# A change to a kernel

A Trainium2 kernel in Tile for eight cores. Each change is traced through the code before it is run; then its result is given, and at the end why.

## The inputs

From the reference program:

~~~python
D_MODEL = 1024
BATCH = 1
SEQ = 256
DEPTH = 2
HEAD_DIM = 64
N_BRANCH = 4
ROPE_THETA = 500000.0
PARTIAL_ROT = HEAD_DIM // 4
Q_BLOCK = 128
NORM_EPS = 1e-6
DSA_HEADS = 4
IDX_HEADS = 8
IDX_DIM = 32
IDX_ROT = IDX_DIM // 4
DSA_TOPK_MAX = 256
SB_HEADS = 4
MOBA_HEADS = 4
MOBA_BLOCK = 256
MOBA_TOPK = 3
MOBA_Q_BLOCK = 64
MLA_HEADS = 4
MLA_Q_RANK = 256
MLA_KV_RANK = 128
MLA_NOPE = 64
MLA_ROPE = 32
MLA_V = 64
BRANCH_WIDTH = 4 * HEAD_DIM
D_FF = 4 * D_MODEL
IN_WIDTHS = (
    DSA_HEADS * HEAD_DIM, DSA_HEADS * HEAD_DIM, DSA_HEADS * HEAD_DIM,
    IDX_HEADS * IDX_DIM, IDX_DIM, IDX_HEADS,
    SB_HEADS * HEAD_DIM, SB_HEADS * HEAD_DIM, SB_HEADS * HEAD_DIM,
    MOBA_HEADS * HEAD_DIM, MOBA_HEADS * HEAD_DIM, MOBA_HEADS * HEAD_DIM,
    MLA_Q_RANK, MLA_KV_RANK, MLA_ROPE,
    N_BRANCH * D_MODEL,
)
N_IN = sum(IN_WIDTHS)
kernel_name = 'hybrid_gated_sparse_sb_moba_mla'
_drawn_inputs = setup_float32
def setup_float32(seed: int = 0) -> dict:
    key = jax.random.key(0)
    ks = jax.random.split(key, 14)
    f32 = jnp.float32
    def nrm(k, shape, scale):
        return jax.random.normal(k, shape, f32) * scale
    return {
        'x': nrm(ks[0], (BATCH, SEQ, D_MODEL), 1.0),
        'norm_mix': 1.0 + nrm(ks[1], (DEPTH, D_MODEL), 0.05),
        'w_in': nrm(ks[2], (DEPTH, D_MODEL, N_IN), D_MODEL ** -0.5),
        'b_gate': nrm(ks[3], (DEPTH, N_BRANCH, D_MODEL), 0.1),
        'mla_q_norm': 1.0 + nrm(ks[4], (DEPTH, MLA_Q_RANK), 0.05),
        'mla_kv_norm': 1.0 + nrm(ks[5], (DEPTH, MLA_KV_RANK), 0.05),
        'w_uq': nrm(ks[6], (DEPTH, MLA_Q_RANK, MLA_HEADS * (MLA_NOPE + MLA_ROPE)), MLA_Q_RANK ** -0.5),
        'w_ukv': nrm(ks[7], (DEPTH, MLA_KV_RANK, MLA_HEADS * (MLA_NOPE + MLA_V)), MLA_KV_RANK ** -0.5),
        'w_branch': nrm(ks[8], (DEPTH, N_BRANCH, BRANCH_WIDTH, D_MODEL), BRANCH_WIDTH ** -0.5),
        'w_out': nrm(ks[9], (DEPTH, D_MODEL, D_MODEL), D_MODEL ** -0.5),
        'norm_mlp': 1.0 + nrm(ks[10], (DEPTH, D_MODEL), 0.05),
        'w_up': nrm(ks[11], (DEPTH, D_MODEL, D_FF), D_MODEL ** -0.5),
        'w_down': nrm(ks[12], (DEPTH, D_FF, D_MODEL), D_FF ** -0.5),
        'norm_final': 1.0 + nrm(ks[13], (D_MODEL,), 0.05),
    }
def setup_float32(seed=0):
    import zlib
    import numpy as np
    out = dict(_drawn_inputs(seed))
    spreads = {}
    factors = {'mla_q_norm': 8.0, 'mla_kv_norm': 4.388}
    for name, (base, spread) in spreads.items():
        noise = np.random.default_rng([zlib.crc32(name.encode()), seed]).standard_normal(out[name].shape)
        drawn = base * np.exp(spread * noise) if base else spread * noise
        out[name] = jnp.asarray(drawn.astype(out[name].dtype))
    for name, factor in factors.items():
        out[name] = (out[name] * factor).astype(out[name].dtype)
    return out
def setup_inputs():
    return {k: jnp.asarray(v).astype(jnp.bfloat16) for k, v in setup_float32(0).items()}
~~~

## The kernel

This version passes the check below. Parts that the changes do not touch are left out, as marked.

~~~python
import ml_dtypes
import numpy as np
import concourse.bass as bass
from concourse import mybir
F32 = mybir.dt.float32
F16 = mybir.dt.float16
I32 = mybir.dt.int32
BF = mybir.dt.bfloat16
ACT = mybir.ActivationFunctionType
ALU = mybir.AluOpType
AX = mybir.AxisListType
CORES = ("core_a", "core_b", "hbm")
GROUPS = [list(range(8))]
S, D = 256, 1024
EPS = 1e-6
NEG = -1e30
REPL = -3e38
def input_shard_spec():
    return {
        "w_branch": (None, None, None, CORES),
        "b_gate": (None, None, CORES),
        "w_out": (None, None, CORES),
        "w_up": (None, None, CORES),
        "w_down": (None, CORES, None),
    }
def _tables():
    pos = np.arange(S, dtype=np.float32)[:, None]
    def cs(n):
        inv = (1.0 / (np.float32(500000.0) ** (np.arange(0, n, 2, dtype=np.float32) / np.float32(n)))).astype(np.float32)
        ang = (pos * inv[None, :]).astype(np.float32)
        c, s = np.cos(ang), np.sin(ang)
        return np.concatenate([c, c, s, -s], axis=1)
    return np.concatenate([cs(16), cs(8), cs(32)], axis=1).astype(np.float32)
def _masks():
    s = np.arange(S)
    causal = np.where(s[None, :] <= s[:, None], 0.0, NEG)
    past = np.where(s[None, :] < s[:, None], 0.0, NEG)
    return np.stack([causal, past], axis=1).astype(ml_dtypes.bfloat16)
def kernel(tc, ins, outs):
# ... lines 40 to 51 left out
    BR = (2, 1, 3, 0)
    SYNC = mybir.DependencyInfo(mybir.DependencyClass.Sync, mybir.DependencyReason.DATA)
    with (
        tc.sbuf_pool(name="const", bufs=1) as cp,
        tc.sbuf_pool(name="wts", bufs=1) as wp,
        tc.sbuf_pool(name="work", bufs=1) as sp,
        tc.sbuf_pool(name="comm", bufs=1) as mp,
        tc.psum_pool(name="psr", bufs=3) as ppr,
        tc.psum_pool(name="psk", bufs=2) as ppk,
        tc.psum_pool(name="psq", bufs=1) as ppq,
        tc.psum_pool(name="psg", bufs=2) as ppg,
        tc.manual_schedule(
            engines={mybir.EngineType.PE, mybir.EngineType.Activation, mybir.EngineType.DVE, mybir.EngineType.Pool, mybir.EngineType.SP}
        ),
    ):
        def ps(shape, dt=F32):
            return ppr.tile(shape, dt, name="ps", tag="ps")
        def ps_k():
            return ppk.tile([128, 512], F32, name="psw", tag="psw")
        def ps_q():
            return ppq.tile([128, 512], F32, name="psq", tag="psq")
        def ps_g():
            return ppg.tile([128, 2, 256], F32, name="psg", tag="psg")
        def ts(eng, out, in0, s1, s2=None, op0=ALU.mult, op1=ALU.bypass):
            if s2 is None and eng is nc.gpsimd and op0 == ALU.mult:
                return eng.tensor_scalar(out=out, in0=in0, scalar1=s1, scalar2=1.0, op0=ALU.mult, op1=ALU.mult)
            if s2 is None:
                return eng.tensor_scalar(out=out, in0=in0, scalar1=s1, scalar2=None, op0=op0)
            return eng.tensor_scalar(out=out, in0=in0, scalar1=s1, scalar2=s2, op0=op0, op1=op1)
        def tt(eng, out, a, b, op=ALU.mult):
            return eng.tensor_tensor(out=out, in0=a, in1=b, op=op)
        W = []
        for l in range(2):
            W.append({
                "wa": wp.tile([128, 8, 1288], BF, name=f"wa{l}"),
                "uq": wp.tile([128, 2, 96], BF, name=f"uq{l}"),
                "ukv": wp.tile([128, 128], BF, name=f"ukv{l}"),
                "wg": wp.tile([128, 8, 4, 128], BF, name=f"wg{l}"),
                "wb": wp.tile([128, 2, 4, 128], BF, name=f"wb{l}"),
                "wo": wp.tile([128, 8, 128], BF, name=f"wo{l}"),
                "wu": wp.tile([128, 8, 512], BF, name=f"wu{l}"),
                "wd": wp.tile([128, 4, 1024], BF, name=f"wd{l}"),
            })
        def dma(o, i):
            return lambda: nc.sync.dma_start(out=o, in_=i)
        def issue(loads, after=None):
            for f in loads:
                d = f()
                if after is not None:
                    tc.add_manual_dep(d.ins, after.ins.name, SYNC, reason="load after")
# ... lines 102 to 105 left out
            def three(col, bases):
                return [
                    dma(wa[:, :, col + 64 * i:col + 64 * i + 64], wi[:, :, bass.ds(sh * 64 + base, 64)])
                    for i, base in enumerate(bases)
                ]
# ... lines 111 to 121 left out
        def gate_loads(l):
            wi = ins["w_in"][l].rearrange("(k p) c -> p k c", p=128)
            return [dma(W[l]["wg"][:, :, n, :], wi[:, :, bass.ds(scid + (3016 + 1024 * n), 128)]) for n in BR]
        def proj_loads(l):
            w = W[l]
            return [
                dma(w["wb"][64 * (b % 2):64 * (b % 2) + 64, b // 2, :, :],
                    ins["w_branch"][l][BR[b]].rearrange("(h p) c -> p h c", p=64))
                for b in range(4)
            ] + [
                dma(w["wo"][:, 4 * i:4 * i + 4, :], ins["w_out"][l].rearrange("(k p) c -> p k c", p=128)[:, 4 * i:4 * i + 4, :])
                for i in range(2)
            ]
        def mlp_loads(l):
            w = W[l]
            wu = ins["w_up"][l].rearrange("(k p) c -> p k c", p=128)
            wd = ins["w_down"][l].rearrange("(k p) c -> p k c", p=128)
            return [dma(w["wu"][:, 2 * i:2 * i + 2, :], wu[:, 2 * i:2 * i + 2, :]) for i in range(4)] + [
                dma(w["wd"][:, i:i + 1, :], wd[:, i:i + 1, :]) for i in range(4)
            ]
        x_nat = sp.tile([128, 2, D], BF, name="x_nat", tag="big2")
        grow = cp.tile([48, 128], BF, name="grow")
        growm = cp.tile([16, 128], BF, name="growm")
        tabk = cp.tile([128, 2, 112], F32, name="tabk")
        tabq = cp.tile([128, 112], F32, name="tabq")
        maskb = cp.tile([128, 2, 256], BF, name="maskb")
        x_own = cp.tile([128, 2, 128], BF, name="x_own")
        A, G, P, M = attn_loads(0), gate_loads(0), proj_loads(0), mlp_loads(0)
# ... lines 150 to 154 left out
        onesf = cp.tile([128, 128], F32, name="onesf")
        nc.vector.memset(onesf[:], 1.0)
        act0 = cp.tile([128, 1], F32, name="act0")
# ... lines 158 to 179 left out
        later = {
            "proj": M[0:4],
            "mrg": M[4:5],
            "wo": M[5:7],
            "up": M[7:8] + L1[0:4],
# ... lines 185 to 189 left out
        onesb = cp.tile([128, 512], BF, name="onesb")
        nc.vector.memset(onesb[:], 1.0)
        wide1 = cp.tile([128, 1152], BF, name="wide1")
        identf = cp.tile([128, 128], F32, name="identf")
        nc.gpsimd.memset(identf[:], 1.0)
        nc.gpsimd.affine_select(
            out=identf[:], in_=identf[:], compare_op=ALU.is_equal, fill=0.0, base=0, pattern=[[-1, 128]], channel_multiplier=1
        )
        nc.gpsimd.memset(wide1[:], 1.0)
        eps8 = cp.tile([128, 1], F32, name="eps8")
        nc.gpsimd.memset(eps8[:], EPS / 8)
        mhalf = cp.tile([128, 3], F32, name="mhalf")
        nc.gpsimd.memset(mhalf[:], -0.5)
        zeros = cp.tile([128, 256], F32, name="zeros")
        nc.gpsimd.memset(zeros[:], 0.0)
        cum = cp.tile([128, 257], F32, name="cum")
        nc.gpsimd.memset(cum[:, 256:257], 1.0)
        ident16 = cp.tile([128, 128], F16, name="ident16")
        identb = cp.tile([128, 128], BF, name="identb")
# ... lines 209 to 211 left out
        def warm(n):
            pw = ps_g()
            for _ in range(n):
                nc.tensor.matmul(pw[:].rearrange("p a b -> p (a b)"), lhsT=onesb[:, 0:128], rhs=onesb[:], start=True, stop=True)
# ... lines 216 to 218 left out
        reg0 = cp.tile([128, 1], F32, name="reg0")
# ... lines 220 to 223 left out
        gmix = cp.tile([128, 16], F32, name="gmix")
        nc.vector.tensor_copy(out=gmix[:], in_=pgm)
        ss0 = cp.tile([128, 2], F32, name="ss0")
        xsq = sp.tile([128, D], BF, name="xsq")
        def square_x(t):
            nc.scalar.activation(out=xsq[:], in_=x_nat[:, t, :], func=ACT.Square, accum_out=ss0[:, t:t + 1])
        for t in range(2):
            square_x(t)
        h0 = mp.tile([128, 2, 8, 128], F16, name="xg_0")
        for k in range(8):
# ... lines 234 to 237 left out
            if k in (4, 7):
                nc.scalar.mul(out=h0[:, :, k, :], in_=ptv, mul=gmix[:, k:k + 1])
            else:
                ts(nc.vector, h0[:, :, k, :], ptv, gmix[:, k:k + 1])
        gf = cp.tile([128, 48], F32, name="gf")
        bgh = cp.tile([128, 8], F32, name="bgh")
        gown = cp.tile([128, 4], F32, name="gown")
        ghalf = cp.tile([128, 2], F32, name="ghalf")
        gq = cp.tile([128, 4], F32, name="gq")
        def setup_gains():
            pgr = ps_q()[:, 0:24].bitcast(BF)
            nc.tensor.transpose(pgr[:, 0:38], grow[0:38, :], identb[0:38, 0:38])
            nc.scalar.copy(out=gf[:, 0:38], in_=pgr[:, 0:38])
            nc.scalar.mul(out=gq[:], in_=gf[:, 32:36], mul=96.0 ** -0.5)
            ts(nc.gpsimd, bgh[:], gf[:, 24:32], 0.5)
        def setup_gains_late():
            nc.vector.tensor_copy(out=gown[:, 0:1], in_=gf[:, bass.ds(vpid, 1)])
            nc.vector.tensor_copy(out=gown[:, 1:2], in_=gf[:, bass.ds(vpid + 8, 1)])
            nc.vector.tensor_copy(out=gown[:, 2:3], in_=gmix[:, bass.ds(vpid + 8, 1)])
            nc.vector.tensor_copy(out=gown[:, 3:4], in_=gf[:, bass.ds(vpid + 16, 1)])
            ts(nc.vector, ghalf[:], gown[:, 0:2], 0.5)
        def rsqrt(v, n, name):
            y = sp.tile([128, 3], F32, name=name)
            tt(nc.gpsimd, y[:, 0:n], v, mhalf[:, 0:n], ALU.pow)
            return y
        def rope_ops(dst, src, C, Sn, shape, n, name, eng=nc.vector):
            a = sp.tile([128] + shape + [2 * n], F32, name=name + "_a")
            b = sp.tile([128] + shape + [2 * n], F32, name=name + "_b")
            return [
                lambda: tt(eng, a[:], src, C),
                lambda: tt(eng, b[:], src, Sn),
                lambda: tt(eng, dst[..., 0:n], a[..., 0:n], b[..., n:2 * n], ALU.add),
                lambda: tt(eng, dst[..., n:2 * n], a[..., n:2 * n], b[..., 0:n], ALU.add),
            ]
        def run(*lists):
            for i in range(max(len(x) for x in lists)):
                for x in lists:
                    if i < len(x):
                        x[i]()
# ... lines 277 to 279 left out
            def ik(t):
                for k in range(8):
                    nc.tensor.matmul(
                        f["p_ik"][:, t, :], lhsT=hT[:, t, k, :], rhs=wa[:, k, 256:288], start=(k == 0), stop=(k == 7)
                    )
            def ck(t):
                for k in range(8):
                    nc.tensor.matmul(
                        f["p_ck"][:, 128 * t:128 * t + 128], lhsT=wa[:, k, 552:680], rhs=hT[:, t, k, :], start=(k == 0), stop=(k == 7)
                    )
            def ck_all(k0, k1):
                for k in range(k0, k1):
                    nc.tensor.matmul(
                        f["p_ck"].rearrange("p (h q) -> p h q", h=2), lhsT=wa[:, k, 552:680], rhs=hT[:, :, k, :],
                        start=(k == 0), stop=(k == 7)
                    )
            def key(t, k0=0, k1=8):
                if "pk" not in f:
                    f["pk"] = ps_k()[:, 0:448].rearrange("p (t c) -> p t c", t=2)
                for k in range(k0, k1):
                    nc.tensor.matmul(
                        f["pk"][:, t, :], lhsT=hT[:, t, k, :], rhs=wa[:, k, 680:904], start=(k == 0), stop=(k == 7)
                    )
            f.update(ik=ik, ck=ck, ck_all=ck_all, key=key)
            return f
        def layer(l, hT, xres, cc, sems, dst, ss, f):
            w = W[l]
            wa, wg = w["wa"], w["wg"]
            last = l == 1
            def send(outt, src, i, **pat):
                inc = cc.remote_dma_broadcast_einops(outt, src, remote_sem=sems[i], **pat)
                cc.wait_inc(sems[i], inc, acquire=[outt])
            def hq(k):
                return hT[:].rearrange("p h k q -> p (h k q)")[:, k * 128:k * 128 + 1152][:, bass.ds(tr, 128)]
            def hall(k):
                return hT[:, :, k, :]
            def v2(ap):
                return ap.rearrange("p (h q) -> p h q", h=2)
# ... lines 318 to 321 left out
            ik16 = sp.tile([128, 2, 4, 32], F16, name="ik16")
            ra = sp.tile([128, 2, 8], F32, name="rik_a")
            rb_ = sp.tile([128, 2, 8], F32, name="rik_b")
            tt(nc.vector, ra[:], p_ik[:, :, 0:8], tabk[:, :, 32:40])
            tt(nc.vector, rb_[:], p_ik[:, :, 0:8], tabk[:, :, 40:48])
            nc.scalar.copy(out=ik16[:, :, :, 8:32], in_=p_ik[:, :, None, 8:32].to_broadcast([128, 2, 4, 24]))
            tt(nc.vector, ik16[:, :, :, 0:4], ra[:, :, None, 0:4].to_broadcast([128, 2, 4, 4]),
               rb_[:, :, None, 4:8].to_broadcast([128, 2, 4, 4]), ALU.add)
            tt(nc.vector, ik16[:, :, :, 4:8], ra[:, :, None, 4:8].to_broadcast([128, 2, 4, 4]),
               rb_[:, :, None, 0:4].to_broadcast([128, 2, 4, 4]), ALU.add)
            vx = sp.tile([128, 3], F32, name="vx")
            if l == 0:
                ts(nc.gpsimd, vx[:, 0:2], ss[:], 1.0 / D, EPS, ALU.mult, ALU.add)
            else:
                nc.vector.tensor_reduce(out=vx[:, 0:2], in_=ss[:, :, :, 0], axis=AX.X, op=ALU.add)
            rs = rsqrt(vx[:, 0:2], 2, "rs")
            p_q1 = ps_k()
            for k in range(8):
                nc.tensor.matmul(p_q1[:, 0:296], lhsT=hq(k), rhs=wa[:, k, 0:296], start=(k == 0), stop=(k == 7))
            iq16 = sp.tile([128, 8, 32], F16, name="iq16")
            iq3 = p_q1[:, 0:256].rearrange("p (h c) -> p h c", c=32)
            riq = rope_ops(iq16[:, :, 0:8], iq3[:, :, 0:8], tabq[:, None, 32:40].to_broadcast([128, 8, 8]),
                           tabq[:, None, 40:48].to_broadcast([128, 8, 8]), [8], 4, "riq")
            run(riq[0:2])
            nc.scalar.copy(out=iq16[:, :, 8:32], in_=iq3[:, :, 8:32])
            iw = sp.tile([128, 8], F32, name="iw")
            nc.scalar.copy(out=iw[:], in_=p_q1[:, 288:296])
            dgr = sp.tile([128, 2, 128], F16, name="dgr_rb")
            ts(nc.vector, dgr[:, 0, :], ident16[:], rs[:, 0:1])
            run(riq[2:4])
            ts(nc.vector, dgr[:, 1, :], ident16[:], rs[:, 1:2])
            p_q2 = ps_q()
            def latent_q(j):
                for k in range(8):
                    nc.tensor.matmul(
                        p_q2[:, 128 * j:128 * j + 128], lhsT=wa[:, k, 296 + 128 * j:424 + 128 * j], rhs=hq(k), start=(k == 0), stop=(k == 7)
                    )
            if l == 1:
                f["ck"](1)
            else:
                warm(2)
            iT = sp.tile([128, 4, 128], F16, name="iT")
            ikT = iT[:, 2:4, :].rearrange("p a b -> p (a b)")
            ptiq = ps([128, 2, 128], F16)
            for j in range(2):
                nc.tensor.transpose(ptiq[:, j, :], iq16[:, 4 * j:4 * j + 4, :].rearrange("p a b -> p (a b)"), ident16[:])
            nc.scalar.copy(out=iT[:, 0:2, :], in_=ptiq[:])
            ptik = ps([128, 2, 128])
            for t in range(2):
                nc.tensor.matmul(
                    ptik[:, t, :], lhsT=ik16[:, t, :, :].rearrange("p a b -> p (a b)"), rhs=dgr[:, t, :], start=True, stop=True
                )
            if l == 1:
                latent_q(0)
            dg = sp.tile([128, 8, 128], F16, name="dg")
            def diag(eng, *heads):
                for hh in heads:
                    ts(eng, dg[:, hh, :], ident16[:], iw[:, hh:hh + 1])
            diag(nc.gpsimd, 6, 3, 7)
            diag(nc.vector, 0, 4)
            nc.vector.tensor_copy(out=iT[:, 2:4, :], in_=ptik[:])
            diag(nc.vector, 1, 5, 2)
            cT = sp.tile([128, 256], F32, name="cT")
            sqc = sp.tile([128, 4, 128], BF, name="sqc")
            cTs = sp.tile([128, 2, 256], BF, name="cTs")
            qTs = sp.tile([128, 2, 256], BF, name="qTs")
            def split(o, i):
                nc.gpsimd.tensor_copy(out=o[:, 0, :], in_=i)
                tt(nc.gpsimd, o[:, 1, :], i, o[:, 0, :], ALU.subtract)
            def latent_k():
                nc.scalar.mul(out=cT[:], in_=p_ck, mul=gf[:, 36 + l:37 + l])
                nc.scalar.activation(out=sqc[:, 0:2, :].rearrange("p a b -> p (a b)"), in_=p_ck, func=ACT.Square, scale=2.0 ** 0.5)
                split(cTs, cT[:])
            if l == 1:
                latent_k()
            rel = sp.tile([128, 8, 256], F16, name="rel", tag="big1")
            psc = [ps([128, 2, 256]) for _ in range(3)] + [ps_g()]
            for j in range(2):
                for g in range(4):
                    nc.tensor.matmul(
                        psc[g][:, j, :], lhsT=iT[32 * g:32 * g + 32, j, :], rhs=ikT[32 * g:32 * g + 32, :], start=True, stop=True
                    )
            for g in range(4):
                if g % 2 == 0:
                    nc.scalar.activation(out=rel[:, 2 * g:2 * g + 2, :], in_=psc[g][:], func=ACT.Relu)
                else:
                    ts(nc.vector, rel[:, 2 * g:2 * g + 2, :], psc[g][:], 0.0, op0=ALU.max)
            if l == 1:
                latent_q(1)
            else:
                f["ck_all"](0, 4)
            p_sc = ps_k()[:, 0:256]
            nc.tensor.matmul(p_sc, lhsT=identb[:], rhs=maskC, start=True, stop=False)
            for g in range(4):
                for j in range(2):
                    nc.tensor.matmul(
                        p_sc, lhsT=dg[:, 4 * j + g, :], rhs=rel[:, 2 * g + j, :], start=False, stop=(g == 3 and j == 1)
                    )
            if l == 0:
                setup_gains()
                f["ck_all"](4, 8)
                latent_q(0)
                latent_q(1)
                latent_k()
            nc.vector.tensor_copy(out=rs[:, 2:3], in_=rs[:, bass.ds(vhalf, 1)])
            nc.vector.tensor_copy(out=vx[:, 2:3], in_=vx[:, bass.ds(vhalf, 1)])
            tks = sp.tile([128, 2, 32], F32, name="tks")
            rq8 = sp.tile([128, 1], F32, name="rq8")
            tqs = sp.tile([128, 32], F32, name="tqs")
            fills = [lambda t=t: ts(nc.vector, tks[:, t, :], tabk[:, t, 0:32], rs[:, t:t + 1]) for t in range(2)] + [
                lambda: ts(nc.vector, rq8[:], rs[:, 2:3], 0.125),
                lambda: ts(nc.vector, tqs[:], tabq[:, 0:32], rq8[:, 0:1]),
            ]
            nc.scalar.activation(
                out=sqc[:, 2:4, :].rearrange("p a b -> p (a b)"), in_=p_q2[:, 0:256], func=ACT.Square
            )
            wk = sp.tile([128, 256], F32, name="wk")
            m8 = sp.tile([128, 8, 8], F32, name="m8")
            tks_ = []
            for i in range(8):
                src = p_sc if i == 0 else wk[:]
                tks_.append(lambda i=i, src=src: nc.vector.max(out=m8[:, i, :], in_=src))
                tks_.append(lambda i=i, src=src: nc.vector.match_replace(
                    out=wk[:], in_to_replace=m8[:, i, :], in_values=src, imm_value=REPL))
            def tk(*fill):
                tks_.pop(0)()
                for f in fill:
                    f()
            if l == 0:
                f["key"](0)
            p_st = ps([128, 4])
            for t in range(2):
                nc.tensor.matmul(p_st[:, t:t + 1], lhsT=sqc[:, t, :], rhs=onesb[:, 0:1], start=True, stop=True)
            for j in range(2):
                nc.tensor.matmul(p_st[:, 2:3], lhsT=sqc[:, 2 + j, :], rhs=onesb[:, 0:1], start=(j == 0), stop=(j == 1))
            vn = sp.tile([128, 3], F32, name="vn")
            st = sp.tile([128, 3], F32, name="st")
            nc.scalar.mul(out=st[:], in_=p_st[:, 0:3], mul=1.0 / 256)
            evx = sp.tile([128, 3], F32, name="evx")
            ts(nc.gpsimd, evx[:], vx[:], EPS)
            tt(nc.gpsimd, vn[:], evx[:], st[:], ALU.add)
            rn = rsqrt(vn[:], 3, "rn")
            qT = sp.tile([128, 2, 128], F32, name="qT")
            for j in range(2):
                nc.scalar.mul(out=qT[:, j, :], in_=p_q2[:, 128 * j:128 * j + 128], mul=gq[:, 2 * l + j:2 * l + j + 1])
            split(qTs, qT[:].rearrange("p a b -> p (a b)"))
            if l == 1:
                f["key"](0, 2, 8)
            f["key"](1)
            pk = f["pk"]
            for k in range(8):
                nc.tensor.matmul(p_q2[:, 256:448], lhsT=hq(k), rhs=wa[:, k, 1096:1288], start=(k == 0), stop=(k == 7))
            kk16 = sp.tile([128, 2, 192], F16, name="kk16")
            krs = sp.tile([128, 2, 32], F32, name="krs")
            qq16 = sp.tile([128, 192], F16, name="qq16")
            def kview(ap):
                return ap.rearrange("p t (h c) -> p t h c", c=64)[:, :, :, 0:16]
            kvq = sp.tile([128, 3, 160], F32, name="kvq")
            kq = kvq[:, :, 64:160]
            rk = rope_ops(kview(kk16[:, :, 0:128]), kview(pk[:, :, 32:160]),
                          tks[:, :, None, 0:16].to_broadcast([128, 2, 2, 16]), tks[:, :, None, 16:32].to_broadcast([128, 2, 2, 16]),
                          [2, 2], 8, "rk")
            rq = rope_ops(qq16[:, 0:128].rearrange("p (h c) -> p h c", c=64)[:, :, 0:16],
                          p_q2[:, 256:384].rearrange("p (h c) -> p h c", c=64)[:, :, 0:16],
                          tqs[:, None, 0:16].to_broadcast([128, 2, 16]), tqs[:, None, 16:32].to_broadcast([128, 2, 16]), [2], 8, "rq_")
            for i in range(5 if l == 1 else 8):
                tk(*fills[i:i + 1])
            for t in range(2):
                nc.scalar.mul(out=krs[:, t, :], in_=pk[:, t, 0:32], mul=rs[:, t:t + 1])
            run(rk[0:2])
            for t in range(2):
                nc.scalar.mul(out=kk16[:, t, :], in_=pk[:, t, 32:224], mul=rs[:, t:t + 1])
# ... lines 494 to 497 left out
            while tks_:
                tk()
            run(rope_ops(kq[:, 0:2, 64:96], krs[:], tabk[:, :, 48:80], tabk[:, :, 80:112], [2], 16, "rkr", nc.gpsimd))
            p_kv = ps([128, 2, 128])
            for t in range(2):
# ... lines 503 to 508 left out
            for j in range(2):
                for i in range(2):
                    nc.tensor.matmul(
                        p_qu[:], lhsT=qTs[:, i, 128 * j:128 * j + 128], rhs=w["uq"][:, j, :], start=(j == 0 and i == 0), stop=(j == 1 and i == 1)
                    )
            qrs = sp.tile([128, 32], F32, name="qrs")
            nc.scalar.mul(out=qrs[:], in_=p_qu[:, 64:96], mul=rn[:, 2:3])
            run(rope_ops(kq[:, 2, 64:96], qrs[:], tabq[:, 48:80], tabq[:, 80:112], [], 16, "rqr", nc.gpsimd))
            nc.scalar.mul(out=kq[:, 2, 0:64], in_=p_qu[:, 0:64], mul=rn[:, 2:3])
            for t in range(2):
                nc.scalar.mul(out=kvq[:, t, 0:128], in_=p_kv[:, t, :], mul=rn[:, t:t + 1])
            vd16 = sp.tile([128, 2, 64], F16, name="vd16")
            nc.gpsimd.tensor_copy(out=vd16[:], in_=kvq[:, 0:2, 0:64])
            pgs = []
            p_v = ps_k()[:, 0:384].rearrange("p (t c) -> p t c", t=2)
            def values(t, k0=0, k1=8):
                for k in range(k0, k1):
                    nc.tensor.matmul(
                        p_v[:, t, :], lhsT=hT[:, t, k, :], rhs=wa[:, k, 904:1096], start=(k == 0), stop=(k == 7)
                    )
            v16 = sp.tile([128, 2, 192], F16, name="v16")
            def value_copy(t, eng=nc.scalar):
                if eng is nc.scalar:
                    nc.scalar.mul(out=v16[:, t, :], in_=p_v[:, t, :], mul=rs[:, t:t + 1])
                else:
                    ts(eng, v16[:, t, :], p_v[:, t, :], rs[:, t:t + 1])
            pgs += [ps_g(), ps_g()]
            def gate_view(b):
                return pgs[b % 2][:, b // 2, :]
            gate_q = [(b, k) for b in range(4) for k in range(8)]
            def gate_mm(n):
                for _ in range(min(n, len(gate_q))):
                    b, k = gate_q.pop(0)
                    nc.tensor.matmul(v2(gate_view(b)), lhsT=wg[:, k, BR[b], :], rhs=hall(k), start=(k == 0), stop=(k == 7))
            if l == 0:
                gate_mm(4)
            else:
                values(0)
                value_copy(0)
            pb_ = ps_q()[:, 0:256]
# ... lines 549 to 558 left out
            kT = sp.tile([128, 6, 128], F16, name="kT")
# ... lines 560 to 575 left out
            rT = sp.tile([96, 3, 128], F32, name="rT")
            nc.scalar.copy(out=rT[:], in_=ptr[:])
            es = sp.tile([128, 256], F32, name="es")
            nc.scalar.activation(out=es[:], in_=p_s[:], func=ACT.Tanh, scale=0.5)
            fail = sp.tile([128, 256], F32, name="fail")
            ts(nc.gpsimd, fail[:], es[:], -0.5, 0.5, ALU.mult, ALU.add)
            rb = sp.tile([128, 256], F32, name="rb")
            nc.scalar.copy(out=rb[:], in_=pb_)
# ... lines 584 to 587 left out
            if l == 0:
                values(0)
            values(1)
            gates = sp.tile([128, 4, 256], F32, name="gates")
            def gate_in(b):
                tt(nc.vector, gates[:, b, :], gate_view(b), rb[:])
            def gate_out(b, c0=0, c1=256):
                n = BR[b]
                nc.scalar.activation(
                    out=gates[:, b, c0:c1], in_=gates[:, b, c0:c1], func=ACT.Tanh, scale=0.5, bias=bgh[:, 4 * l + n:4 * l + n + 1]
                )
            def row_max(p_l, mask, name):
                ld = sp.tile([128, 256], F32, name="ld" + name)
                nm = sp.tile([128, 1], F32, name="nm" + name)
                nc.vector.tensor_tensor_reduce(
                    out=ld[:], in0=p_l, in1=mask, scale=-1.0, scalar=3e38, op0=ALU.add, op1=ALU.min, accum_out=nm[:]
                )
                return ld, nm
            def exps(ld, nm, name):
                pe = sp.tile([128, 256], F16, name="pe" + name)
                rsum = sp.tile([128, 1], F32, name="rsum" + name)
                nc.scalar.activation(out=pe[:], in_=ld[:], func=ACT.Exp, bias=nm[:, 0:1], scale=-1.0, accum_out=rsum[:])
                return pe, rsum
            dgi = sp.tile([128, 3, 128], F16, name="dgi")
            def inverse(i, rsum, eng):
                ri = sp.tile([128, 1], F32, name=f"ri{i}")
                nc.vector.reciprocal(out=ri[:], in_=rsum[:])
                ts(eng, dgi[:, i, :], ident16[:], ri[:, 0:1])
            def p_trans(pn, ptp=None):
                if ptp is None:
                    ptp = ps([128, 2, 128], F16)[:]
                for t in range(2):
                    nc.tensor.transpose(ptp[:, t, :], pn[:, t * 128:(t + 1) * 128], ident16[:])
                return ptp
            def p_copy(ptp, name, eng):
                pT = sp.tile([128, 2, 128], F16, name="pT" + name)
                (nc.scalar.copy if eng is nc.scalar else eng.tensor_copy)(out=pT[:], in_=ptp)
                return pT
            def pv(pT, v, dst_ps, base):
                for t in range(2):
                    nc.tensor.matmul(dst_ps[base:base + 64, :], lhsT=v(t), rhs=pT[:, t, :], start=(t == 0), stop=(t == 1))
            maskD = sp.tile([128, 256], BF, name="maskD")
            def mask_topk():
                ts(nc.vector, maskD[:], wk[:], -2e38, NEG, ALU.is_gt, ALU.mult)
            asb = sp.tile([128, 256], F16, name="asb")
            def scan():
                nc.vector.tensor_tensor_scan(
                    out=cum[:, 0:256][:, ::-1], data0=fail[:, ::-1], data1=zeros[:], initial=1.0, op0=ALU.mult, op1=ALU.max
                )
            def stick():
                tt(nc.vector, asb[:], cum[:, 1:257], cum[:, 0:256], ALU.subtract)
            def trans_s():
                return p_trans(asb, ps_k()[:, 0:128].bitcast(F16).rearrange("p (t q) -> p t q", t=2))
            def inv_row(p_ri, j, r):
                nc.tensor.matmul(p_ri[64 * j:64 * j + 64, :], lhsT=onesb[:, 0:64], rhs=r, start=True, stop=True)
            oT = [sp.tile([128, 128], F16, name=f"oT{i}") for i in range(2)]
            og = [dst["og0"], dst["og1"]]
            rirow = [sp.tile([128, 128], F32, name=f"rirow{i}") for i in range(2)]
            def output(i, p_o):
                o = tt(nc.vector, oT[i][:], p_o, rirow[i][:])
                if i == 1:
                    issue(later["proj1" if last else "proj"], o)
                send(og[i][:], oT[i][:], i, repeat="R p f -> S p R f")
            mask_topk()
            ld_d = row_max(p_d, maskD[:], "d")
            ld_m = row_max(p_m[:], maskC, "m")
            scan()
            ld_l = row_max(p_l[:], maskC, "l")
            stick()
            pe_d, rsum_d = exps(*ld_d, "d")
            if l == 1:
                value_copy(1)
            pe_m, rsum_m = exps(*ld_m, "m")
            if l == 0:
                value_copy(0)
            pe_l, rsum_l = exps(*ld_l, "l")
            if l == 0:
                value_copy(1)
            inverse(1, rsum_d, nc.gpsimd)
            inverse(0, rsum_m, nc.gpsimd)
            gate_mm(0 if l == 0 else 8)
            pt_d = p_trans(pe_d)
            gate_mm(2 if l == 0 else 4)
            pt_m = p_trans(pe_m)
            pT_d = p_copy(pt_d, "d", nc.vector)
            pT_m = p_copy(pt_m, "m", nc.vector if l == 0 else nc.scalar)
            pt_s = trans_s()
            gate_mm(3 if l == 0 else 1)
            pt_l = p_trans(pe_l)
            gate_mm(1 if l == 0 else 3)
            pT_s = p_copy(pt_s, "s", nc.vector)
            p_ri0, p_ri1 = ps([128, 128])[:], ps([128, 128])[:]
            inv_row(p_ri0, 1, ident16[:])
            inv_row(p_ri0, 0, dgi[:, 0, :])
            nc.scalar.copy(out=rirow[0][:], in_=p_ri0)
            inverse(2, rsum_l, nc.vector)
            pT_l = p_copy(pt_l, "l", nc.scalar)
            p_o0, p_o1 = ps_k()[:, 0:128], ps_q()[:, 0:128]
            pv(pT_m, lambda t: v16[:, t, 64:128], p_o0, 0)
            pv(pT_s, lambda t: v16[:, t, 128:192], p_o0, 64)
            gate_in(0)
            output(0, p_o0)
            inv_row(p_ri1, 1, dgi[:, 1, :])
            inv_row(p_ri1, 0, dgi[:, 2, :])
            nc.scalar.copy(out=rirow[1][:], in_=p_ri1)
            gate_mm(3 if l == 0 else 4)
            pv(pT_d, lambda t: v16[:, t, 0:64], p_o1, 64)
            pv(pT_l, lambda t: vd16[:, t, :], p_o1, 0)
            output(1, p_o1)
            gate_out(0)
            gate_mm(32)
            for b in range(1, 4):
                gate_in(b)
                gate_out(b)
            def proj(b, p_p, h0=0, h1=2):
                ogv = og[b // 2][:].rearrange("p (r h) q -> p h r q", h=4)
                for hh in range(4):
                    for i in range(2):
                        nc.tensor.matmul(
                            v2(p_p[i])[:, h0:h1, :], lhsT=w["wb"][64 * i:64 * i + 64, b // 2, hh, :],
                            rhs=ogv[64 * i:64 * i + 64, hh, h0:h1, :], start=(hh == 0), stop=(hh == 3)
                        )
            prs = [sp.tile([128, 256], F16, name=f"prod{b}") for b in range(4)]
            def gated(b, p_p, c0=0, c1=256):
                nc.vector.scalar_tensor_tensor(
                    out=prs[b][:, c0:c1], in0=gates[:, b, c0:c1], scalar=1.0, in1=p_p[:, c0:c1], op0=ALU.add, op1=ALU.mult
                )
            halves = ((0, 128), (128, 256))
            p_p = [ps([128, 256])[:] for _ in range(2)]
            proj(0, p_p)
            p_p += [ps_k()[:, 0:256] for _ in range(2)]
            p_p += [ps([128, 256])[:], ps_q()[:, 0:256]]
            proj(2, p_p[2:4], 0, 1)
            proj(2, p_p[4:6], 1, 2)
            mrg = sp.tile([128, 2, 128], F16, name="mrg")
            mg = dst["mg"]
            def merge(h):
                c0, c1 = halves[h]
                p_sum = ps_g()[:, 0, 0:128]
                for b in range(4):
                    nc.tensor.matmul(p_sum, lhsT=ident16[:], rhs=prs[b][:, c0:c1], start=(b == 0), stop=(b == 3))
                d = nc.scalar.copy(out=mrg[:, h, :], in_=p_sum)
                if l == 0 and h == 1:
                    issue(later["mrg"], d)
                send(mg[:, h], mrg[:, h, :], 2 + h, repeat="R p f -> S p R f")
            for h, (c0, c1) in enumerate(halves):
                for b in range(4):
                    gated(b, p_p[b if b < 2 else b + 2 * h], c0, c1)
            warm(2)
            merge(0)
            warm(1)
            merge(1)
            if l == 0:
                pxo = ps([128, 256], BF)
                for t in range(2):
                    nc.tensor.transpose(pxo[:, t * 128:(t + 1) * 128], x_own[:, t, :], identb[:])
                nc.scalar.copy(out=xres[:], in_=pxo[:])
            if l == 0:
                setup_gains_late()
            xpre = sp.tile([128, 256], F32, name="xpre")
            ts(nc.vector, xpre[:], xres[:], gown[:, l:l + 1])
            if last:
                dgf = sp.tile([128, 128], BF, name="dgf")
                ts(nc.vector, dgf[:], identb[:], gown[:, 3:4])
            warm(4)
            if last:
                p_gf = ps_q()[:, 0:128]
                nc.tensor.matmul(p_gf, lhsT=onesb[:, 0:128], rhs=dgf[:], start=True, stop=True)
                gfin = sp.tile([128, 128], F32, name="gfin")
                nc.scalar.copy(out=gfin[:], in_=p_gf)
            x2h = sp.tile([128, 2, 128], F16, name="x2h")
            x2g = dst["x2g"]
            p_x = [ps([128, 128]) for _ in range(2)]
            for h, (c0, c1) in enumerate(halves):
                for k in range(8):
                    mm = nc.tensor.matmul(p_x[h][:], lhsT=w["wo"][:, k, :], rhs=mg[:, h, k, :], start=(k == 0), stop=(k == 7))
                if l == 0 and h == 1:
                    issue(later["wo"], mm)
                nc.vector.scalar_tensor_tensor(
                    out=x2h[:, h, :], in0=p_x[h][:], scalar=ghalf[:, l:l + 1], in1=xpre[:, c0:c1], op0=ALU.mult, op1=ALU.add
                )
                send(x2g[:, h], x2h[:, h, :], 4 + h, repeat="R p f -> S p R f")
            x2 = mp.tile([128, 256], F32, name="x2")
            for h, (c0, c1) in enumerate(halves):
                nc.vector.scalar_tensor_tensor(
                    out=x2[:, c0:c1], in0=p_x[h][:], scalar=0.5, in1=xres[:, c0:c1], op0=ALU.mult, op1=ALU.add
                )
            def ss_square(xf, name):
                sqo = sp.tile([128, 256], BF, name="sqo" + name)
                n = xf.shape[1]
                nc.scalar.activation(out=sqo[:, 0:n], in_=xf, func=ACT.Square)
                return sqo[:, 0:n], n // 128
            def ss_send(sq, outt, i, name):
                sqo, n = sq
                pss = ps([128, 2])
                for t in range(n):
                    nc.tensor.matmul(
                        pss[:, t:t + 1], lhsT=sqo[:, t * 128:(t + 1) * 128], rhs=onesb[:, 0:1], start=True, stop=True
                    )
                ssl = sp.tile([128, 2], F32, name="ssl" + name)
                c = nc.scalar.activation(
                    out=ssl[:, 0:n], in_=pss[:, 0:n], func=ACT.Identity, scale=1.0 / D, bias=eps8[:, 0:1]
                )
                if l == 0 and name in ("2", "n1"):
                    issue(later["up" if name == "2" else "xn1"], c)
                send(outt, ssl[:, 0:n], i, repeat="R p f -> S p R f")
            sq2 = ss_square(x2[:], "2")
            warm(3)
            px2 = ps([128, 256])
            for h, (c0, c1) in enumerate(halves):
                nc.tensor.transpose(px2[:, c0:c1], x2[:, c0:c1], identf[:])
            x2T = sp.tile([128, 256], F32, name="x2T")
            nc.scalar.copy(out=x2T[:], in_=px2[:])
            uT = sp.tile([128, 2, 4, 128], BF, name="uT")
            pus = [[ps_g()[:, 0, 0:128] for _ in range(2)] + [ps_k()[:, 0:128] for _ in range(2)]]
            def up(h):
                for m in range(4):
                    for k in range(8):
                        mm = nc.tensor.matmul(
                            pus[h][m], lhsT=w["wu"][:, k, m * 128:(m + 1) * 128], rhs=x2g[:, h, k, :],
                            start=(k == 0), stop=(k == 7)
                        )
                    if m == 0 and h == 0:
                        ss_send(sq2, dst["ss2"][:], 6, "2")
                    ur = sp.tile([128, 128], BF, name=f"ur{m % 2}")
                    nc.scalar.activation(out=ur[:], in_=pus[h][m], func=ACT.Relu)
                    tt(nc.vector, uT[:, h, m, :], ur[:], pus[h][m])
                    if h == 1 and m == 2:
                        scales()
            ssr = sp.tile([128, 2], F32, name="ssr")
            r2 = sp.tile([128, 2], F32, name="r2")
            r2d = sp.tile([128, 2], F32, name="r2d")
            dgs = sp.tile([128, 2, 128], F32, name="dgs")
            dgr2 = sp.tile([128, 2, 128], F32, name="dgr2")
            dgr2s = sp.tile([128, 2, 256], BF, name="dgr2s")
            def scales():
                nc.vector.tensor_reduce(out=ssr[:], in_=dst["ss2"][:].rearrange("p r t -> p t r"), axis=AX.X, op=ALU.add)
                nc.vector.reciprocal(out=r2[:], in_=ssr[:])
                if not last:
                    for t in range(2):
                        ts(nc.vector, dgr2[:, t, :], identf[:], r2[:, t:t + 1])
                if last:
                    ts(nc.vector, r2d[:], r2[:], D ** -0.5)
                else:
                    split(dgr2s, dgr2[:].rearrange("p a b -> p (a b)"))
                for t in range(2):
                    ts(nc.gpsimd, dgs[:, t, :], identf[:], ssr[:, t:t + 1])
            up(0)
            pus.append([ps([128, 128])[:] for _ in range(3)] + [ps_q()[:, 0:128]])
            up(1)
            part = sp.tile([128, 2, 8, 128], BF, name="part", tag="big1")
            def down(p_, h, m):
                for k in range(4):
                    nc.tensor.matmul(
                        p_, lhsT=w["wd"][:, k, m * 128:(m + 1) * 128], rhs=uT[:, h, k, :], start=(k == 0), stop=(k == 3)
                    )
            def pair(pd, h, j):
                for i in range(2):
                    down(pd[:, 128 * i:128 * i + 128], h, 2 * j + i)
                o, i = part[:, h, 2 * j:2 * j + 2, :], pd.rearrange("p (a b) -> p a b", a=2)
                if j % 2 == 0:
                    return nc.scalar.copy(out=o, in_=i)
                return nc.vector.tensor_copy(out=o, in_=i)
            pg = dst["pg"]
            for j in range(4):
                cpy = pair(ps_g()[:, 0, :] if j < 2 else ps_k()[:, 0:256], 0, j)
            if l == 0:
                issue(later["part"], cpy)
            send(pg[:, 0], part[:, 0], 7, rearrange="R p S f -> S p R f")
            pair(ps([128, 256])[:], 1, 0)
            if not last:
# ... lines 859 to 862 left out
            if not last:
                r2row = sp.tile([128, 256], F32, name="r2row")
                nc.scalar.copy(out=r2row[:], in_=p_r2)
                r2g = sp.tile([128, 256], F32, name="r2g")
                nc.scalar.mul(out=r2g[:], in_=p_r2, mul=gown[:, 2 + l:3 + l])
            pair(ps([128, 256])[:], 1, 2)
            pd = [ps_q()[:, 0:128], ps_g()[:, 0, 0:128]]
            down(pd[0], 1, 6)
            nc.vector.tensor_copy(out=part[:, 1, 6, :], in_=pd[0])
            down(pd[1], 1, 7)
            nc.scalar.copy(out=part[:, 1, 7, :], in_=pd[1])
            send(pg[:, 1], part[:, 1], 8, rearrange="R p S f -> S p R f")
            xn = dst["xn"]
            xr = mp.tile([128, 256], F32, name=f"xres_{(l + 1) % 2}")
            xh = sp.tile([128, 2, 128], F16, name="xh")
            g = None if last else first(1, xn)
            def part_sum(h):
                c0, c1 = halves[h]
                p_s2 = ps([128, 128])
                nc.tensor.matmul(p_s2[:], lhsT=x2T[:, c0:c1], rhs=dgs[:, h, :], start=True, stop=False)
                for k in range(8):
                    nc.tensor.matmul(p_s2[:], lhsT=identb[:], rhs=pg[:, h, k, :], start=False, stop=(k == 7))
                return p_s2
            def residual(h, p_s2):
                c0, c1 = halves[h]
                d = tt(nc.vector, xh[:, h, :], p_s2[:], r2g[:, c0:c1])
                send(xn[:, h], xh[:, h, :], 9 + h, repeat="R p f -> S p R f")
                if h == 0:
                    issue(later["xn0"], d)
                tt(nc.vector, xr[:, c0:c1], p_s2[:], r2row[:, c0:c1])
                return ss_square(xr[:, c0:c1], f"n{h}")
            def part_sum_last(h):
                c0, c1 = halves[h]
                p_s2 = ps([128, 128])
                nc.tensor.matmul(p_s2[:], lhsT=dgs[:, h, :], rhs=x2T[:, c0:c1], start=True, stop=False)
                for k in range(8):
                    nc.tensor.matmul(p_s2[:], lhsT=pg[:, h, k, :], rhs=identb[:], start=False, stop=(k == 7))
                return p_s2
            def residual_last(h, p_s2):
                sqo = sp.tile([128, 128], BF, name=f"sqol{h}")
                ssl = sp.tile([128, 1], F32, name=f"ssll{h}")
                nc.scalar.activation(out=sqo[:], in_=p_s2[:], func=ACT.Square, scale=r2d[:, h:h + 1], accum_out=ssl[:])
                send(dst["ssn"][:, h], ssl[:], 11 + h, repeat="R p f -> S p R f")
                nc.vector.scalar_tensor_tensor(
                    out=xh[:, h, :], in0=p_s2[:], scalar=r2[:, h:h + 1], in1=gfin[:], op0=ALU.mult, op1=ALU.mult
                )
                send(xn[:, h], xh[:, h, :], 9 + h, repeat="R p f -> S p R f")
            if last:
                residual_last(0, part_sum_last(0))
                warm(2)
                p_s2 = part_sum_last(1)
                r3.append(final_scale(dst["ssn"], 0))
                residual_last(1, p_s2)
            else:
                sq = residual(0, part_sum(0))
                warm(3)
                p_s2 = part_sum(1)
                ss_send(sq, dst["ssn"][:, 0], 11, "n0")
                sq = residual(1, p_s2)
                g["ik"](0)
                g["ck"](0)
                ss_send(sq, dst["ssn"][:, 1], 12, "n1")
                g["key"](0, 0, 2)
            return xn, xr, g
        r3 = []
        def final_scale(ssn, t):
            ss3 = sp.tile([128, 1], F32, name=f"ss3_{t}")
            nc.vector.tensor_reduce(out=ss3[:], in_=ssn[:, t, :, 0], axis=AX.X, op=ALU.add)
            v3 = sp.tile([128, 1], F32, name=f"vx_{t}")
            ts(nc.vector, v3[:], ss3[:], EPS, op0=ALU.add)
            return rsqrt(v3[:], 1, f"rs_{t}")
        xres = mp.tile([128, 256], F32, name="xres_0")
        hT, ss = h0, ss0
        f = first(0, h0)
        for l in range(2):
            dst = {
                "og0": mp.tile([128, 8, 128], F16, name="og0"),
                "og1": mp.tile([128, 8, 128], F16, name="og1"),
                "mg": mp.tile([128, 2, 8, 128], F16, name="mg"),
                "x2g": mp.tile([128, 2, 8, 128], F16, name="x2g"),
                "pg": mp.tile([128, 2, 8, 128], BF, name="pg"),
                "xn": mp.tile([128, 2, 8, 128], F16, name=f"xg_{(l + 1) % 2}"),
                "ss2": mp.tile([128, 8, 2], F32, name="ss2"),
                "ssn": mp.tile([128, 2, 8, 1], F32, name=f"ssn{l}"),
            }
            with tc.collective(replica_groups=GROUPS, shared_outs=[t[:] for t in dst.values()], sems=13) as cc:
                hT, xres, f = layer(l, hT, xres, cc, cc.sems, dst, ss, f)
                ss = dst["ssn"]
        r3.append(final_scale(ss, 1))
        for t in range(2):
            y = sp.tile([128, 8, 128], BF, name=f"y{t}", tag=f"y{t}")
            nc.scalar.mul(out=y[:, 0:2, :], in_=hT[:, t, 0:2, :], mul=r3[t][:, 0:1])
            ts(nc.vector, y[:, 2:8, :], hT[:, t, 2:8, :], r3[t][:, 0:1])
            nc.sync.dma_start(
                out=out[0].rearrange("(t p) d -> t p d", p=128)[t], in_=y[:].rearrange("p a b -> p (a b)")
            )
~~~

## The check

Each version is built for the chip and then run in the instruction-level simulator with its race detector on. The run must end, and the outputs must be finite and agree with the reference within bounds. A version can fail by a data race, a semaphore race, a deadlock, NaN or inf, wrong values, a read of memory that it has not written, or a refusal by the build. The simulator fills memory that was never written with NaN and refuses most reads of bytes that still belong to an earlier tile. Tile gives a tile its slot at its first write; tiles of one tag take their slots in the order in which the code first writes them, while other ready work may be reordered; a deadlock over slots is found when the kernel is built. The race detector takes semaphore waits and drains, with what follows from them, as order. Queue order serves between TensorE's matmuls and transposes, except in the row-tile case below; on another engine it does not order a compute instruction's write after an earlier compute instruction's read, whatever the distance. It also counts as data races, when nothing orders them, two engines on one PSUM bank and 32-partition quadrant, reads included; two matmuls from different row tiles of one tiling mode into one bank and quadrant; and two Pool instructions in which different Q7 cores both read or both write the same 16 partitions, the cores being counted from each operand's start partition. A wait on an engine's compute instruction covers its earlier compute instructions. Most reads of SBUF or PSUM bytes last written under another tensor's name are refused, padding included.

## Change 1, to the kernel above

~~~diff
--- before.py
+++ after.py
@@ -405,7 +405,7 @@
                 if g % 2 == 0:
                     nc.scalar.activation(out=rel[:, 2 * g:2 * g + 2, :], in_=psc[g][:], func=ACT.Relu)
                 else:
-                    ts(nc.vector, rel[:, 2 * g:2 * g + 2, :], psc[g][:], 0.0, op0=ALU.max)
+                    [ts((nc.gpsimd if (g==3 and q==1) else nc.vector), rel[:, 2 * g+q, :], psc[g][:,q,:], 0.0, op0=ALU.max) for q in range(2)]
             if l == 1:
                 latent_q(1)
             else:
~~~

### Trace

1. There is one hunk, in the relu loop over `g`. The odd-`g` line `ts(nc.vector, rel[:, 2 * g:2 * g + 2, :], psc[g][:], 0.0, op0=ALU.max)` becomes a list comprehension over `q` in 0, 1. Each call writes `rel[:, 2 * g+q, :]` ([128, 256] F16, SBUF, tag `big1`) and reads `psc[g][:,q,:]` ([128, 256] F32, PSUM). The engine is `nc.gpsimd` when `g==3 and q==1`, else `nc.vector`. No semaphore, pool tag or tile allocation is altered.

2. Loop by hand. For g=0, Activation writes `rel[:, 0:2, :]`. For g=1, q=0: Vector writes `rel[:, 2, :]` from `psc[1][:,0,:]`; q=1: Vector writes `rel[:, 3, :]` from `psc[1][:,1,:]`. For g=2, Activation writes `rel[:, 4:6, :]`. For g=3, q=0: Vector writes `rel[:, 6, :]` from `psc[3][:,0,:]`; q=1: Pool writes `rel[:, 7, :]` from `psc[3][:,1,:]`. Together the writes cover indices 0 to 7, each once, so the consumer `rhs=rel[:, 2 * g + j, :]` finds every slice written under the same tile name. Coverage and shapes agree: [128, 256] in and out.

3. Are the names bound? `q` is the comprehension variable and is used inside the comprehension's element, where `g` is visible from the enclosing function `layer`. The lambda-free `ts` call runs at once, so no late binding arises. The Python is sound.

4. Which memory is `psc[3]`? The list is `psc = [ps([128, 2, 256]) for _ in range(3)] + [ps_g()]`. Its element 3 is `ps_g()`, which returns `ppg.tile([128, 2, 256], F32, name="psg", tag="psg")`, and `ppg` is `tc.psum_pool(name="psg", bufs=2)`. The tile is 2 × 256 × 4 = 2048 bytes per partition, one whole PSUM bank. The matmul `psc[g][:, j, :]` writes it, which is where TensorE must write. So the Pool instruction's `in0` is an operand in PSUM.

5. Does `ts` reroute a Pool call? Its first branch needs `s2 is None and eng is nc.gpsimd and op0 == ALU.mult`; here `op0` is `ALU.max`, so that branch is skipped. The second branch, `if s2 is None`, issues `eng.tensor_scalar(out=out, in0=in0, scalar1=s1, scalar2=None, op0=op0)` with `eng` = `nc.gpsimd`. The engine is named outright, not `nc.any`, so no engine pick can move it. No copy to SBUF stands between.

6. Is that operand legal? The Trainium skill's PSUM page states that GpSimd has neither a read nor a write port to PSUM, and that any GpSimd operation with a PSUM operand fails the back end's verifier. The instruction therefore breaks a hardware rule statically, on every schedule and in both layers, since the condition does not depend on `l`. A comparison with some of the other Pool calls printed: `split(cTs, cT[:])` reads `cT`, an `sp` tile; `ts(nc.gpsimd, fail[:], es[:], ...)` reads `es`, an `sp` tile; `ts(nc.gpsimd, dgs[:, t, :], identf[:], ssr[:, t:t + 1])` reads SBUF. None of these has a PSUM operand, nor has any other Pool call printed, so the new call is of a new kind.

7. Remaining places, briefly. Does Vector's split of one instruction into two alter bank order? For g=1 both reads of `psc[1]` are on Vector and write disjoint slices, so nothing new meets there. The g=3 pair would have Vector and Pool reading one PSUM bank; that question of ordering only arises if the Pool instruction is accepted. Pool's neighbours in issue order would be `diag(nc.gpsimd, 6, 3, 7)` (and for l == 1 the `split` in `latent_k`) before; these write `dg` and `cTs`, not `rel`, so no data flows from them into the new call.

8. Could the slot of `rel` matter? `rel` shares `big1` with `part`; the first write is still the g=0 Activation, so slot order stays. No space changes.

9. Weighing: coverage, names and shapes close; the engine and memory pairing does not. The Pool `tensor_scalar` reading `psc[3][:,1,:]` is certain to be emitted and is a static violation, met while building, ahead of any run-time race between Vector and Pool on that bank. The forecast is a refusal by the build for an operand that GpSimd cannot reach. The small remaining doubt is whether the refusal appears at the builder or only in the simulator.

Verdict before the run: the build refuses it (chance of passing: 2 in 100).

### Result

The version was refused by the build.

~~~text
ValueError: I-387 (InstTensorScalarPtr): ins[0], tensor 'psg_373', is in PSUM, which the Pool engine (nc.gpsimd) cannot read or write, and the compiler refuses it. Issue this instruction on nc.vector or nc.scalar, or give it a tensor in SBUF
~~~

## Trying a fix

Steps 4 to 6 found it: the refused `ins[0]`, 'psg_373', is `psc[3]` from `ps_g()`, read by `nc.gpsimd` when `g==3 and q==1`. That quarter needs an engine with a PSUM port; Activation keeps it off Vector without staging. No other printed Pool call reads PSUM.

~~~diff
--- before.py
+++ after.py
@@ -406,5 +406,9 @@
                     nc.scalar.activation(out=rel[:, 2 * g:2 * g + 2, :], in_=psc[g][:], func=ACT.Relu)
                 else:
-                    [ts((nc.gpsimd if (g==3 and q==1) else nc.vector), rel[:, 2 * g+q, :], psc[g][:,q,:], 0.0, op0=ALU.max) for q in range(2)]
+                    for q in range(2):
+                        if g == 3 and q == 1:
+                            nc.scalar.activation(out=rel[:, 2 * g + q, :], in_=psc[g][:, q, :], func=ACT.Relu)
+                        else:
+                            ts(nc.vector, rel[:, 2 * g + q, :], psc[g][:, q, :], 0.0, op0=ALU.max)
             if l == 1:
                 latent_q(1)
~~~

Activation can read `psc[3]`, and its `ACT.Relu` gives the same F16 values as the maximum with zero. Slices 0 to 7 of `rel` are still written once, and no tile is added. The new risk is Vector and Activation reading one PSUM bank; Tile serialises two engines on a bank within one tensor, as it already must for `p_q1`. A cycle of waits is unlikely, so the version should pass. Chance of passing: 94 in 100.

The patched version passed the check.

The run confirms that the refusal is gone and that the check finds no other fault; the patched version was not run on a chip. The patch cures the fault: Activation has a PSUM port. It gives up Pool's share of the relu; the split and Vector's relief of slice 7 stay. Another place to mend is a Vector copy of that quarter to SBUF, with Pool taking the maximum there; that was not run.

## Why change 1 failed

The deciding rule is in the Trainium skill's PSUM page and in the message: Pool can neither read nor write PSUM. Before the change the odd-`g` relu ran on `nc.vector`, which can read PSUM, so the scores needed no copy to SBUF first.

On a chip. The build refuses this version, so no program exists and nothing reaches a chip.

The trace in hindsight. The forecast was right. Steps 4 to 6 decided it, and they hold. The result settles the doubt left in step 9: the refusal comes from the build, before any simulation. The meeting of Vector and Pool on one bank, raised in step 7, was not run; in the patched version Vector and Activation read that bank, and the check passed. No step rested on left-out lines.

To carry over. When a change puts an instruction on `nc.gpsimd`, trace each tensor operand, the output included, to the pool it came from, and through any helper that picks the instruction; a PSUM tile there is refused.
